# A change to a kernel

A Trainium2 kernel in Tile for eight cores. Each change is traced through the code before it is run; then its result is given, and at the end why.

## The inputs

From the reference program:

~~~python
D_MODEL = 2048
BATCH = 1
SEQ = 512
DEPTH = 1
D_MIX = D_MODEL
D_ATTN = D_MIX // 2
D_CONV = D_MIX - D_ATTN
ATTN_HEAD_DIM = 64
ATTN_VALUE_DIM = 2 * ATTN_HEAD_DIM
N_ATTN_HEADS = D_ATTN // ATTN_VALUE_DIM
QK_COLS = N_ATTN_HEADS * 2 * ATTN_HEAD_DIM
V_COLS = N_ATTN_HEADS * ATTN_VALUE_DIM
GLU_COLS = 2 * D_CONV
D_IN_PROJ = 2 * QK_COLS + V_COLS + GLU_COLS
CONV_WIDTH = 31
QUERY_BLOCK = 128
REL_BUCKETS = 32
REL_MAX_EXACT = REL_BUCKETS // 2
REL_MAX_DISTANCE = 128
PEER_HEADS = 8
PEER_N_KEYS = 128
PEER_N_EXPERTS = PEER_N_KEYS * PEER_N_KEYS
PEER_KEY_DIM = 256
PEER_HALF_DIM = PEER_KEY_DIM // 2
PEER_TOPK = 16
PEER_TOKEN_BLOCK = 128
LN_EPS = 1e-5
DEEPNORM_ALPHA = (2.0 * DEPTH) ** 0.25
DEEPNORM_BETA = (8.0 * DEPTH) ** -0.25
kernel_name = "hybrid_diffattn_conformer_peer_deepnorm"
_drawn_inputs = setup_float32
def setup_float32(seed: int = 0) -> dict:
    key = jax.random.key(0)
    ks = jax.random.split(key, 24)
    f32 = jnp.float32
    nrm = lambda k, shape: jax.random.normal(k, shape, f32)
    L = DEPTH
    return {
        "x": nrm(ks[0], (BATCH, SEQ, D_MODEL)),
        "w_in": nrm(ks[1], (L, D_MODEL, D_IN_PROJ)) * D_MODEL ** -0.5,
        "b_glu": 0.02 * nrm(ks[2], (L, GLU_COLS)),
        "conv_w": nrm(ks[3], (L, CONV_WIDTH, D_CONV)) * CONV_WIDTH ** -0.5,
        "conv_b": 0.02 * nrm(ks[4], (L, D_CONV)),
        "conv_ln_g": 1.0 + 0.02 * nrm(ks[5], (L, D_CONV)),
        "conv_ln_b": 0.02 * nrm(ks[6], (L, D_CONV)),
        "lambda_q1": 0.1 * nrm(ks[7], (L, ATTN_HEAD_DIM)),
        "lambda_k1": 0.1 * nrm(ks[8], (L, ATTN_HEAD_DIM)),
        "lambda_q2": 0.1 * nrm(ks[9], (L, ATTN_HEAD_DIM)),
        "lambda_k2": 0.1 * nrm(ks[10], (L, ATTN_HEAD_DIM)),
        "subln_g": 1.0 + 0.02 * nrm(ks[11], (L, ATTN_VALUE_DIM)),
        "rel_bias": 0.1 * nrm(ks[12], (REL_BUCKETS, N_ATTN_HEADS)),
        "w_out": nrm(ks[13], (L, D_MIX, D_MODEL)) * (D_MIX ** -0.5) * DEEPNORM_BETA,
        "ln1_g": 1.0 + 0.02 * nrm(ks[14], (L, D_MODEL)),
        "ln1_b": 0.02 * nrm(ks[15], (L, D_MODEL)),
        "peer_wq": nrm(ks[16], (L, D_MODEL, PEER_HEADS * PEER_KEY_DIM)) * D_MODEL ** -0.5,
        "peer_keys": nrm(ks[17], (L, PEER_HEADS, 2, PEER_N_KEYS, PEER_HALF_DIM)) * PEER_HALF_DIM ** -0.5,
        "peer_u": nrm(ks[18], (L, PEER_N_EXPERTS, D_MODEL)) * D_MODEL ** -0.5,
        "peer_v": nrm(ks[19], (L, PEER_N_EXPERTS, D_MODEL)) * DEEPNORM_BETA,
        "ln2_g": 1.0 + 0.02 * nrm(ks[20], (L, D_MODEL)),
        "ln2_b": 0.02 * nrm(ks[21], (L, D_MODEL)),
    }
def setup_float32(seed=0):
    import zlib
    import numpy as np
    out = dict(_drawn_inputs(seed))
    spreads = {}
    factors = {'b_glu': 2.91,
     'conv_ln_g': 2.832,
     'conv_ln_b': 3.117,
     'lambda_q2': 3.453,
     'lambda_k2': 5.172,
     'ln2_g': 8.247,
     'ln2_b': 7.945,
     'lambda_q1': 3.561,
     'lambda_k1': 4.627,
     'subln_g': 2.932}
    for name, (base, spread) in spreads.items():
        noise = np.random.default_rng([zlib.crc32(name.encode()), seed]).standard_normal(out[name].shape)
        drawn = base * np.exp(spread * noise) if base else spread * noise
        out[name] = __import__('jax').numpy.asarray(drawn.astype(out[name].dtype))
    for name, factor in factors.items():
        out[name] = (out[name] * factor).astype(out[name].dtype)
    return out
def setup_inputs():
    return {k: jnp.asarray(v).astype(jnp.bfloat16) for k, v in setup_float32(0).items()}
~~~

## The kernel

This version passes the check below.

~~~python
import math
import numpy as np
from concourse import mybir
import concourse.bass as bass
from concourse.kernels.custom_comms.mesh import tile_mesh_allgather_device, tile_mesh_alltoall_device
C8 = ("core_a", "core_b", "hbm")
BF = mybir.dt.bfloat16
HF = mybir.dt.float16
F32 = mybir.dt.float32
U32 = mybir.dt.uint32
ALU = mybir.AluOpType
ACT = mybir.ActivationFunctionType
AX = mybir.AxisListType
ALPHA = 2.0 ** 0.25
EPS = 1e-5
NEG = -1e30
G8 = [list(range(8))]
N_PE_T = 3
MB = mybir.EngineType
def input_shard_spec():
    return {
        "conv_w": (None, None, C8),
        "conv_b": (None, C8),
        "conv_ln_g": (None, C8),
        "conv_ln_b": (None, C8),
        "rel_bias": (None, C8),
        "w_out": (None, None, C8),
        "peer_wq": (None, None, C8),
        "peer_keys": (None, C8, None, None, None),
        "peer_u": (None, C8, None),
        "peer_v": (None, C8, None),
    }
def _bucket_onehot():
    j = np.arange(640)
    dist = 511 - j
    n = np.maximum(dist, 1).astype(np.float32)
    large = 16 + (np.log(n / 16) / math.log(8.0) * 16 + 1e-4).astype(np.int32)
    large = np.minimum(large, 31)
    b = np.where(dist < 16, np.maximum(dist, 0), large)
    oh = np.zeros((33, 640), np.float32)
    oh[b, j] = 1.0
    oh[:32, dist < 0] = 0.0
    oh[32, dist < 0] = 1.0
    return oh
def kernel(tc, ins, outs):
    nc = tc.nc
    out = outs[0]
    f16 = np.float16
    c_ident = nc.inline_tensor(np.eye(128).astype(f16), name="c_ident")
    c_blk = nc.inline_tensor((np.kron(np.eye(16), np.ones((8, 8))) / 2048.0).astype(np.float32), name="c_blk")
    c_iota = nc.inline_tensor(np.tile(np.arange(128).astype(f16), (128, 1)), name="c_iota")
    c_iota16 = nc.inline_tensor(np.tile(np.tile(np.repeat(np.arange(16), 16), 2).astype(f16), (128, 1)), name="c_iotas")
    c_oh = nc.inline_tensor(_bucket_onehot().astype(f16), name="c_oh")
    pid = nc.sync.partition_id()
    pida = nc.scalar.partition_id()
    V, S, PE, PL = nc.vector, nc.scalar, nc.tensor, nc.gpsimd
    with (
        tc.sbuf_pool(name="persist", bufs=1) as pp,
        tc.psum_pool(name="psum", bufs=1) as psp,
        tc.tile_pool(name="dram", bufs=1, space=bass.MemoryType.DRAM) as dp,
    ):
        NB = {"mm": 3, "tp": 2, "sm": 2, "g": 1}
        def bank(tag, shape=(128, 512), dt=F32):
            return psp.tile(list(shape), dt, name="b_" + tag, tag=tag, bufs=NB[tag])
        ut = [pp.tile([128, 16, 128], BF, name=f"ut{i}", tag=f"u{i}") for i in range(16)]
        x1T = pp.tile([128, 8, 2, 512], HF, name="x1T")
        wqs = pp.tile([128, 16, 256], BF, name="wqs")
        identb = pp.tile([128, 128], BF, name="identb")
        identh = pp.tile([128, 128], HF, name="identh")
        blk = pp.tile([128, 128], F32, name="blk")
        iota = pp.tile([128, 128], HF, name="iota")
        iotaX = pp.tile([128, 128, 16], HF, name="iotaX")
        iota16 = pp.tile([128, 2, 16, 16], HF, name="iota16")
        gb = pp.tile([128, 4, 256], BF, name="gb")
        cst = pp.tile([128, 8], F32, name="cst")
        keysT = pp.tile([128, 2, 128], BF, name="keysT")
        yn = pp.tile([128, 4, 256], HF, name="yn")
        V.memset(cst[:, 0:8], -0.5)
        with tc.sbuf_pool(name="ph1", bufs=1) as p1:
            xT = p1.tile([128, 16, 512], BF, name="xT")
            wsrc = ins["w_in"][0].rearrange("(k p) c -> p k c", p=128)
            offs = [4096, 3072, 0, 1024, 2048]
            w = [p1.tile([128, 16, 128], BF, name=f"w{i}", tag=f"w{i}") for i in range(5)]
            for lo, hi in ((0, 8), (8, 12), (12, 16)):
                nc.sync.dma_start_transpose(out=xT[:, lo:hi, :], in_=ins["x"][0, :, lo * 128:hi * 128])
            S.dma_start(out=identh[:], in_=c_ident[:, :])
            cwb = p1.tile([31, 128], BF, name="cwb")
            S.dma_start(out=cwb[:], in_=ins["conv_w"][0])
            vecs = p1.tile([128, 12], BF, name="vecs")
            vecf = p1.tile([128, 12], F32, name="vecf")
            def load_w(i, q, p):
                q.dma_start(out=w[i][:], in_=wsrc[:, :, bass.ds(p * 128 + offs[i], 128)])
            load_w(0, S, pida)
            load_w(1, S, pida)
            for i in range(2):
                S.dma_start(out=vecs[:, i:i + 1], in_=ins["b_glu"][0, bass.ds(pida * 128 + 1024 * i, 128)].unsqueeze(1))
            for i in range(2, 5):
                load_w(i, nc.sync, pid)
            cbz = p1.tile([128, 128], BF, name="cbz")
            PL.memset(cbz[:], 0.0)
            PL.dma_start(out=cbz[0:1, :], in_=ins["conv_b"][:, :])
            rbr = p1.tile([32, 1], BF, name="rbr")
            PL.dma_start(out=rbr[:], in_=ins["rel_bias"][:, :])
            oh = p1.tile([33, 640], HF, name="oh")
            PL.dma_start(out=oh[:], in_=c_oh[:, :])
            lamv = p1.tile([64, 4], BF, name="lamv")
            for i, nm in enumerate(("lambda_q1", "lambda_k1", "lambda_q2", "lambda_k2")):
                PL.dma_start(out=lamv[:, i:i + 1], in_=ins[nm][0].unsqueeze(1))
            for i, nm in enumerate(("conv_ln_g", "conv_ln_b", "subln_g")):
                PL.dma_start(out=vecs[:, 3 + i:4 + i], in_=ins[nm][0, 0:128].unsqueeze(1))
            onerow = p1.tile([128, 128], BF, name="onerow")
            ones = p1.tile([128, 128], F32, name="ones")
            hp = p1.tile([128, 544], HF, name="hp")
            q0 = p1.tile([128, 512], HF, name="q0")
            q1 = p1.tile([128, 512], HF, name="q1")
            wo = p1.tile([128, 16, 256], BF, name="wo")
            xo = p1.tile([128, 4, 256], BF, name="xo")
            kraw = p1.tile([128, 2, 128], BF, name="kraw")
            kT = p1.tile([128, 512], HF, name="kT")
            rbx = p1.tile([33, 128], BF, name="rbx")
            cb = p1.tile([128, 640], BF, name="cb")
            cbd = dp.tile([128 * 640], BF, name="cbd")
            TB = p1.tile([128, 512], BF, name="TB")
            diag = p1.tile([128, 31, 128], BF, name="diag", tag="diag")
            un = [p1.tile([128, 2048], BF, name=f"un{i}", tag=f"w{i}") for i in range(N_PE_T)]
            def load_un(i):
                nc.sync.dma_start(out=un[i][:], in_=ins["peer_u"][0, i * 128:(i + 1) * 128, :])
            def u_transpose(i):
                for hh in range(2):
                    ptu = bank("tp", (128, 8, 128), BF)
                    for k in range(8):
                        kk = hh * 8 + k
                        PE.transpose(ptu[:, k], un[i][:, kk * 128:(kk + 1) * 128], identb[:])
                    S.activation(ut[i][:, hh * 8:hh * 8 + 8], ptu[:], ACT.Copy)
            def rstd(dst, var, eps):
                PL.tensor_scalar(out=dst, in0=var, scalar1=eps, scalar2=None, op0=ALU.add)
                PL.tensor_tensor(out=dst, in0=dst, in1=cst[:, 0:dst.shape[1]], op=ALU.pow)
            with tc.manual_schedule(engines={MB.PE, MB.DVE, MB.Activation, MB.Pool, MB.SP}):
                V.memset(onerow[:], 0.0)
                V.memset(onerow[0:1, :], 1.0)
                V.memset(ones[:], 1.0)
                V.memset(hp[:, 0:30], 0.0)
                V.memset(rbx[32:33, :], NEG)
                PL.memset(q0[64:128, :], 0.0)
                PL.memset(q1[0:64, :], 0.0)
                V.tensor_copy(out=identb[:], in_=identh[:])
                pcw = bank("tp", (128, 32), BF)
                PE.transpose(pcw[:, 0:31], cwb[:], identb[0:31, 0:31])
                cwT = p1.tile([128, 31], F32, name="cwT")
                V.tensor_scalar(out=cwT[:], in0=pcw[:, 0:31], scalar1=0.5, scalar2=None, op0=ALU.mult)
                V.tensor_copy(out=rbx[0:32, :], in_=rbr[:].to_broadcast([32, 128]))
                for lo, n in ((0, 512), (512, 128)):
                    pb = bank("sm")
                    PE.matmul(pb[:, 0:n], rbx[:], oh[:, lo:lo + n], start=True, stop=True)
                    S.activation(cb[:, lo:lo + n], pb[:, 0:n], ACT.Copy)
                for j in range(31):
                    V.tensor_scalar(out=diag[:, j], in0=identb[:], scalar1=cwT[:, j:j + 1], scalar2=None, op0=ALU.mult)
                V.tensor_copy(out=vecf[:, 0:2], in_=vecs[:, 0:2])
                V.tensor_scalar(out=vecf[:, 1:2], in0=vecf[:, 1:2], scalar1=0.5, scalar2=None, op0=ALU.mult)
                V.tensor_copy(out=vecf[:, 3:6], in_=vecs[:, 3:6])
                V.tensor_scalar(out=vecf[:, 3:5], in0=vecf[:, 3:5], scalar1=0.5, scalar2=None, op0=ALU.mult)
                V.tensor_scalar(out=vecf[:, 5:6], in0=vecf[:, 5:6], scalar1=0.8, scalar2=None, op0=ALU.mult)
                prod = p1.tile([64, 2], F32, name="prod")
                lv = lamv[:].rearrange("p (a b) -> p a b", b=2)
                V.tensor_tensor(out=prod[:].unsqueeze(2), in0=lv[:, :, 0:1], in1=lv[:, :, 1:2], op=ALU.mult)
                nc.sync.dma_start(out=cbd[:].rearrange("(p f) -> p f", p=128), in_=cb[:])
                wov = ins["w_out"][0].rearrange("(k p) c -> p k c", p=128)
                nc.sync.dma_start(out=wo[:, 8:16], in_=wov[:, 8:16])
                nc.sync.dma_start(out=TB[:], in_=cbd[127:127 + 639 * 128].rearrange("(p f) -> p f", f=639)[:, 0:512])
                nc.sync.dma_start(out=wo[:, 0:8], in_=wov[:, 0:8])
                nc.sync.dma_start(out=xo[:], in_=ins["x"][0].rearrange("(q p) d -> p q d", p=128)[:, :, bass.ds(pid * 256, 256)])
                load_un(0)
                load_un(1)
                nc.sync.dma_start(out=wqs[:], in_=ins["peer_wq"][0].rearrange("(k p) c -> p k c", p=128))
                nc.sync.dma_start(out=kraw[:], in_=ins["peer_keys"][0, 0].rearrange("c n d -> n c d"))
                nc.sync.dma_start(out=blk[:], in_=c_blk[:, :])
                nc.sync.dma_start(out=iota[:], in_=c_iota[:, :])
                nc.sync.dma_start(out=iota16[:], in_=c_iota16[:, :].rearrange("p (c a b) -> p c a b", c=2, a=16))
                for i, nm in enumerate(("ln2_g", "ln2_b", "ln1_g", "ln1_b")):
                    nc.sync.dma_start(out=gb[:, i], in_=ins[nm][0].rearrange("(c f) -> c f", c=8).partition_broadcast(16))
                load_un(2)
                for i, (nm, lo) in enumerate((("ln1_g", 0), ("ln1_g", 128), ("ln1_b", 0), ("ln1_b", 128))):
                    nc.sync.dma_start(out=vecs[:, 6 + i:7 + i], in_=ins[nm][0, bass.ds(pid * 256 + lo, 128)].unsqueeze(1))
                pg = bank("mm")
                pa = bank("mm")
                for lo, hi in ((0, 8), (8, 12), (12, 16)):
                    for ps, i in ((pg, 0), (pa, 1)):
                        for k in range(lo, hi):
                            PE.matmul(ps[:], w[i][:, k, :], xT[:, k, :], start=(k == 0), stop=(k == 15))
                plam = bank("sm")
                PE.matmul(plam[:, 0:2], ones[0:64, :], prod[:], start=True, stop=True)
                th = p1.tile([128, 512], F32, name="th", tag="th")
                S.activation(th[:], pg[:], ACT.Tanh, bias=vecf[:, 1:2], scale=0.5)
                V.tensor_scalar(out=th[:], in0=th[:], scalar1=1.0, scalar2=None, op0=ALU.add)
                V.scalar_tensor_tensor(out=hp[:, 30:542], in0=pa[:], scalar=vecf[:, 0:1], in1=th[:], op0=ALU.add, op1=ALU.mult)
                elam = p1.tile([128, 2], F32, name="elam")
                S.activation(elam[:], plam[:, 0:2], ACT.Exp)
                nlam = p1.tile([128, 1], F32, name="nlam")
                V.tensor_tensor(out=nlam[:], in0=elam[:, 1:2], in1=elam[:, 0:1], op=ALU.subtract)
                V.tensor_scalar(out=nlam[:], in0=nlam[:], scalar1=-0.2, scalar2=None, op0=ALU.add)
                def proj(ps, i):
                    for k in range(16):
                        PE.matmul(ps[:], w[i][:, k, :], xT[:, k, :], start=(k == 0), stop=(k == 15))
                pq = bank("mm")
                proj(pq, 2)
                S.activation(q0[0:64, :], pq[0:64, :], ACT.Copy, scale=0.125)
                S.activation(q1[64:128, :], pq[64:128, :], ACT.Copy, scale=0.125)
                pk = bank("mm")
                proj(pk, 3)
                V.tensor_copy(out=kT[:], in_=pk[:])
                pc = bank("sm", (128, 4, 128))
                bs = p1.tile([128, 4, 6], F32, name="bs")
                def conv(t):
                    for j in range(31):
                        PE.matmul(pc[:, t], hp[:, t * 128 + j:t * 128 + j + 128], diag[:, j], start=(j == 0), stop=False)
                    PE.matmul(pc[:, t], onerow[:], cbz[:], start=False, stop=True)
                    V.bn_stats(out=bs[:, t], in_=pc[:, t])
                bsa = p1.tile([128, 8, 24], F32, name="bsa")
                mvc = p1.tile([128, 4, 2], F32, name="mvc")
                rsc = p1.tile([128, 4], F32, name="rsc")
                bsv = bsa[:].rearrange("p r (t s) -> p t r s", t=4)
                mixo = p1.tile([128, 512], HF, name="mixo")
                mixc = p1.tile([128, 8, 512], HF, name="mixc", tag="diag")
                def conv_ln():
                    for t in range(4):
                        V.bn_aggr(out=mvc[:, t], in_=bsv[:, t])
                    rstd(rsc[:], mvc[:, :, 1], EPS)
                def conv_act():
                    zc = p1.tile([128, 4, 128], HF, name="zc")
                    ptc = bank("tp", (128, 4, 128), HF)
                    for t in range(4):
                        V.tensor_scalar(out=zc[:, t], in0=pc[:, t], scalar1=mvc[:, t, 0:1], scalar2=rsc[:, t:t + 1], op0=ALU.subtract, op1=ALU.mult)
                        PE.transpose(ptc[:, t], zc[:, t], identh[:])
                    th2 = p1.tile([128, 512], F32, name="th2", tag="th")
                    zz = p1.tile([128, 512], F32, name="zz")
                    pcv = ptc[:].rearrange("p t f -> p (t f)")
                    for c in (slice(0, 256), slice(256, 512)):
                        V.tensor_scalar(out=zz[:, c], in0=pcv[:, c], scalar1=vecf[:, 3:4], scalar2=vecf[:, 4:5], op0=ALU.mult, op1=ALU.add)
                        S.activation(th2[:, c], pcv[:, c], ACT.Tanh, bias=vecf[:, 4:5], scale=vecf[:, 3:4])
                        V.scalar_tensor_tensor(out=mixo[:, c], in0=th2[:, c], scalar=1.0, in1=zz[:, c], op0=ALU.add, op1=ALU.mult)
                    tile_mesh_allgather_device(tc, mixc[:], mixo[:], "R p f -> S p R f", replica_groups=G8)
                pexp = p1.tile([128, 4, 2, 512], HF, name="pexp")
                zsum = p1.tile([128, 4, 2], F32, name="zsum")
                nmx = p1.tile([128, 4, 2], F32, name="nmx")
                vt = p1.tile([128, 4, 128], HF, name="vt")
                pv = bank("g", (128, 4, 128))
                rz = p1.tile([128, 4], F32, name="rz")
                sc1 = p1.tile([128, 4], F32, name="sc1")
                ez = p1.tile([128, 4], F32, name="ez")
                ss = p1.tile([128, 4], F32, name="ss")
                mixa = [p1.tile([128, 8, 256], HF, name=f"mixa{h}") for h in range(2)]
                PT = [None] * 4
                pts = [None] * 4
                po = [None] * 2
                def score(qb):
                    n = 128 * (qb + 1)
                    for c, qc in ((0, q0), (1, q1)):
                        ps = bank("mm")
                        PE.matmul(ps[:, 0:n], qc[:, qb * 128:(qb + 1) * 128], kT[:, 0:n], start=True, stop=False)
                        PE.matmul(ps[:, 0:n], identb[:], TB[:, 512 - n:512], start=False, stop=True)
                        V.tensor_reduce(out=nmx[:, qb, c:c + 1], in_=ps[:, 0:n], axis=AX.X, op=ALU.max, negate=True)
                        S.activation(pexp[:, qb, c, 0:n], ps[:, 0:n], ACT.Exp, bias=nmx[:, qb, c:c + 1], accum_out=zsum[:, qb, c:c + 1])
                def vproj(t):
                    for k in range(16):
                        PE.matmul(pv[:, t], xT[:, k, t * 128:(t + 1) * 128], w[4][:, k, :], start=(k == 0), stop=(k == 15))
                    S.activation(vt[:, t], pv[:, t], ACT.Copy)
                def att_p(qb):
                    n = 128 * (qb + 1)
                    sl = slice(qb, qb + 1)
                    V.reciprocal(out=rz[:, sl], in_=zsum[:, qb, 1:2])
                    V.scalar_tensor_tensor(out=sc1[:, sl], in0=zsum[:, qb, 0:1], scalar=nlam[:, 0:1], in1=rz[:, sl], op0=ALU.mult, op1=ALU.mult)
                    P = p1.tile([128, 512], HF, name="P", tag="P", bufs=2)
                    V.scalar_tensor_tensor(out=P[:, 0:n], in0=pexp[:, qb, 1, 0:n], scalar=sc1[:, sl], in1=pexp[:, qb, 0, 0:n], op0=ALU.mult, op1=ALU.add)
                    pts[qb] = bank("tp", (128, 512), HF)
                    for kb in range(qb + 1):
                        PE.transpose(pts[qb][:, kb * 128:(kb + 1) * 128], P[:, kb * 128:(kb + 1) * 128], identh[:])
                def att_t(qb):
                    n = 128 * (qb + 1)
                    PT[qb] = p1.tile([128, 512], HF, name=f"PT{qb}")
                    V.tensor_copy(out=PT[qb][:, 0:n], in_=pts[qb][:, 0:n])
                def att_b(qb):
                    if qb % 2 == 0:
                        po[qb // 2] = bank("sm", (128, 2, 128))
                    p_ = po[qb // 2][:, qb % 2]
                    for kb in range(qb + 1):
                        PE.matmul(p_, PT[qb][:, kb * 128:(kb + 1) * 128], vt[:, kb], start=(kb == 0), stop=(kb == qb))
                    junk = p1.tile([128, 128], F32, name="junk", tag="junk", bufs=2)
                    S.activation(junk[:], p_, ACT.Square, accum_out=ss[:, qb:qb + 1])
                def att_s(h):
                    hs = slice(2 * h, 2 * h + 2)
                    V.scalar_tensor_tensor(out=ez[:, hs], in0=zsum[:, hs, 0], scalar=EPS, in1=zsum[:, hs, 0], op0=ALU.mult, op1=ALU.mult)
                    V.scalar_tensor_tensor(out=ss[:, hs], in0=ss[:, hs], scalar=1.0 / 128, in1=ez[:, hs], op0=ALU.mult, op1=ALU.add)
                    PL.tensor_tensor(out=ss[:, hs], in0=ss[:, hs], in1=cst[:, 0:2], op=ALU.pow)
                def att_c(h):
                    pt2 = bank("tp", (128, 2, 128), HF)
                    for qb in (2 * h, 2 * h + 1):
                        on = p1.tile([128, 128], HF, name="on", tag="on", bufs=2)
                        V.tensor_scalar(out=on[:], in0=po[h][:, qb % 2], scalar1=ss[:, qb:qb + 1], scalar2=None, op0=ALU.mult)
                        PE.transpose(pt2[:, qb % 2], on[:], identh[:])
                    mo = p1.tile([128, 256], HF, name=f"mo{h}")
                    V.tensor_scalar(out=mo[:], in0=pt2[:].rearrange("p a b -> p (a b)"), scalar1=vecf[:, 5:6], scalar2=None, op0=ALU.mult)
                    tile_mesh_allgather_device(tc, mixa[h][:], mo[:], "R p f -> S p R f", replica_groups=G8)
                y = p1.tile([128, 4, 256], F32, name="y")
                bs2 = p1.tile([128, 4, 6], F32, name="bs2")
                mv1 = p1.tile([128, 4, 2], F32, name="mv1")
                rs1 = p1.tile([128, 4], F32, name="rs1")
                x1o = [p1.tile([128, 2, 256], HF, name=f"x1o{h}") for h in range(2)]
                bsa2 = [p1.tile([128, 8, 12], F32, name=f"bsa2{h}") for h in range(2)]
                pw = [None] * 4
                def wout_c(t):
                    pw[t] = bank("mm" if t < 3 else "g")
                    for k in range(8):
                        PE.matmul(pw[t][:, 0:256], mixc[:, k, t * 128:(t + 1) * 128], wo[:, 8 + k, :], start=(k == 0), stop=False)
                def wout_a(h):
                    for t in (2 * h, 2 * h + 1):
                        for k in range(8):
                            PE.matmul(pw[t][:, 0:256], mixa[h][:, k, (t % 2) * 128:(t % 2 + 1) * 128], wo[:, k, :], start=False, stop=(k == 7))
                        V.scalar_tensor_tensor(out=y[:, t], in0=pw[t][:, 0:256], scalar=1.0 / ALPHA, in1=xo[:, t], op0=ALU.mult, op1=ALU.add)
                        V.bn_stats(out=bs2[:, t], in_=y[:, t])
                    tile_mesh_allgather_device(tc, bsa2[h][:], bs2[:, 2 * h:2 * h + 2].rearrange("p t s -> p (t s)"), "R p f -> S p R f", replica_groups=G8)
                def ln1(h):
                    bv = bsa2[h][:].rearrange("p r (t s) -> p t r s", t=2)
                    for t in (2 * h, 2 * h + 1):
                        V.bn_aggr(out=mv1[:, t], in_=bv[:, t % 2])
                    rstd(rs1[:, 2 * h:2 * h + 2], mv1[:, 2 * h:2 * h + 2, 1], EPS / (ALPHA * ALPHA))
                    ptx = bank("tp", (128, 2, 2, 128), HF)
                    for t in (2 * h, 2 * h + 1):
                        V.tensor_scalar(out=yn[:, t], in0=y[:, t], scalar1=mv1[:, t, 0:1], scalar2=rs1[:, t:t + 1], op0=ALU.subtract, op1=ALU.mult)
                        for b in range(2):
                            PE.transpose(ptx[:, b, t % 2], yn[:, t, b * 128:(b + 1) * 128], identh[:])
                    for b in range(2):
                        V.tensor_scalar(out=x1o[h][:, b], in0=ptx[:, b].rearrange("p a f -> p (a f)"), scalar1=vecf[:, 6 + b:7 + b], scalar2=vecf[:, 8 + b:9 + b], op0=ALU.mult, op1=ALU.add)
                    tile_mesh_allgather_device(tc, x1T[:, :, :, h * 256:(h + 1) * 256], x1o[h][:], "R p b f -> S p R b f", replica_groups=G8)
                for t in range(4):
                    conv(t)
                    score(t)
                tile_mesh_allgather_device(tc, bsa[:], bs[:].rearrange("p t s -> p (t s)"), "R p f -> S p R f", replica_groups=G8)
                att_p(0)
                att_p(1)
                att_t(0)
                att_t(1)
                vproj(0)
                vproj(1)
                att_b(0)
                att_b(1)
                att_s(0)
                conv_ln()
                att_p(2)
                att_p(3)
                att_t(2)
                vproj(2)
                att_c(0)
                att_t(3)
                conv_act()
                vproj(3)
                att_b(2)
                att_b(3)
                att_s(1)
                u_transpose(0)
                att_c(1)
                for t in range(4):
                    wout_c(t)
                wout_a(0)
                V.tensor_copy(out=vecf[:, 6:10], in_=vecs[:, 6:10])
                wout_a(1)
                u_transpose(1)
                ln1(0)
                u_transpose(2)
                ln1(1)
                for c in range(2):
                    pk_ = bank("tp", (128, 128), BF)
                    PE.transpose(pk_[:], kraw[:, c], identb[:])
                    S.activation(keysT[:, c], pk_[:], ACT.Copy)
        x1 = x1T[:].rearrange("p r b f -> p (r b) f")
        with tc.sbuf_pool(name="ph2", bufs=1, reuse_waits="tile") as p2:
            q2 = p2.tile([128, 2, 512], HF, name="q2")
            he = p2.tile([128, 4, 16, 128], HF, name="he")
            vv = []
            def load_v(i):
                t_ = p2.tile([128, 2048], BF, name=f"vv{i}") if i < 4 else pp.tile([128, 2048], BF, name=f"vv{i}", tag=f"u{i - 4}")
                nc.sync.dma_start(out=t_[:], in_=ins["peer_v"][0, i * 128:(i + 1) * 128, :])
                vv.append(t_)
            sps = {}
            pkrs = {}
            def sub_scores(t):
                sps[t] = ps = bank("sm")
                for c in range(2):
                    PE.matmul(ps[:, c * 128:(c + 1) * 128], q2[:, c, t * 128:(t + 1) * 128], keysT[:, c], start=True, stop=True)
            def topk(t):
                ps = sps[t]
                def tl(shape, dt, name):
                    return p2.tile(shape, dt, name=name, tag=name, bufs=2)
                v12 = tl([128, 2, 16], F32, "v12")
                i12 = tl([128, 2, 16], U32, "i12")
                s2t = tl([128, 2, 128], F32, "s2t")
                for c in range(2):
                    sl = ps[:, c * 128:(c + 1) * 128]
                    V.max(out=v12[:, c, 0:8], in_=sl)
                    V.match_replace(out=s2t[:, c], in_to_replace=v12[:, c, 0:8], in_values=sl, imm_value=-3e38)
                    V.max_index(out=i12[:, c, 0:8], in_max=v12[:, c, 0:8], in_values=sl)
                    V.max(out=v12[:, c, 8:16], in_=s2t[:, c])
                    V.max_index(out=i12[:, c, 8:16], in_max=v12[:, c, 8:16], in_values=s2t[:, c])
                cand = tl([128, 16, 16], F32, "cand")
                V.tensor_tensor(out=cand[:], in0=v12[:, 0].unsqueeze(2).to_broadcast([128, 16, 16]), in1=v12[:, 1].unsqueeze(1).to_broadcast([128, 16, 16]), op=ALU.add)
                sc = tl([128, 16], F32, "sc")
                ci = tl([128, 16], U32, "ci")
                cf = cand[:].rearrange("p a b -> p (a b)")
                cand2 = tl([128, 256], F32, "cand2")
                V.max(out=sc[:, 0:8], in_=cf)
                V.match_replace(out=cand2[:], in_to_replace=sc[:, 0:8], in_values=cf, imm_value=-3e38)
                V.max_index(out=ci[:, 0:8], in_max=sc[:, 0:8], in_values=cf)
                V.max(out=sc[:, 8:16], in_=cand2[:])
                V.max_index(out=ci[:, 8:16], in_max=sc[:, 8:16], in_values=cand2[:])
                nm = tl([128, 2], F32, "nm")
                V.tensor_scalar(out=nm[:, 0:1], in0=sc[:, 0:1], scalar1=-0.5, scalar2=None, op0=ALU.mult)
                ee = tl([128, 2, 16], F32, "ee")
                S.activation(ee[:, 0], sc[:], ACT.Tanh, bias=nm[:, 0:1], scale=0.5)
                V.tensor_scalar(out=ee[:, 1], in0=ee[:, 0], scalar1=-1.0, scalar2=1.0, op0=ALU.mult, op1=ALU.add)
                V.reciprocal(out=ee[:, 1], in_=ee[:, 1])
                V.scalar_tensor_tensor(out=ee[:, 0], in0=ee[:, 0], scalar=1.0, in1=ee[:, 1], op0=ALU.add, op1=ALU.mult, accum_out=nm[:, 1:2])
                V.reciprocal(out=nm[:, 0:1], in_=nm[:, 1:2])
                pkr = tl([128, 3, 16], HF, "pkr")
                V.tensor_scalar(out=pkr[:, 0], in0=ee[:, 0], scalar1=nm[:, 0:1], scalar2=1.0 / ALPHA, op0=ALU.mult, op1=ALU.mult)
                ab = tl([128, 2, 16], U32, "ab")
                V.tensor_scalar(out=ab[:, 0], in0=ci[:], scalar1=4, scalar2=None, op0=ALU.logical_shift_right)
                V.tensor_scalar(out=ab[:, 1], in0=ci[:], scalar1=15, scalar2=None, op0=ALU.bitwise_and)
                abf = tl([128, 2, 16], HF, "abf")
                V.tensor_copy(out=abf[:], in_=ab[:])
                eq = tl([128, 2, 16, 16], HF, "eq")
                V.tensor_tensor(out=eq[:], in0=abf[:].unsqueeze(2).to_broadcast([128, 2, 16, 16]), in1=iota16[:], op=ALU.is_equal)
                V.tensor_tensor(out=eq[:], in0=eq[:], in1=i12[:].unsqueeze(3).to_broadcast([128, 2, 16, 16]), op=ALU.mult)
                with nc.allow_low_precision(reason="one nonzero term per sum, an integer below 128"):
                    V.tensor_reduce(out=pkr[:, 1:3], in_=eq[:].rearrange("p c a k -> p c k a"), axis=AX.X, op=ALU.add)
                pkrs[t] = pkr
            def send(t):
                pt3 = bank("tp", (128, 128), HF)
                PE.transpose(pt3[0:48, :], pkrs[t][:].rearrange("p c k -> p (c k)"), identh[:])
                pkt = p2.tile([48, 128], HF, name="pkt", tag="pkt", bufs=2)
                S.activation(pkt[:], pt3[0:48, :], ACT.Copy)
                pr = p2.tile([128, 3, 16], HF, name="pr", tag="pr", bufs=4)
                tile_mesh_alltoall_device(tc, pr[:], pkt[:].rearrange("q (s j) -> q s j", s=8), "R (c k) S j -> S (R k) c j", sizes={"c": 3}, replica_groups=G8)
                prs[t] = pr
            def onehots(t):
                pr = prs[t]
                def bc(c):
                    return pr[:, c].unsqueeze(1).to_broadcast([128, 128, 16])
                A = p2.tile([128, 128, 16], HF, name="A", tag="A", bufs=1)
                B = p2.tile([128, 128, 16], HF, name="B", tag="B", bufs=1)
                V.tensor_tensor(out=B[:], in0=iotaX[:], in1=bc(2), op=ALU.is_equal)
                V.tensor_tensor(out=A[:], in0=iotaX[:], in1=bc(1), op=ALU.is_equal)
                V.tensor_tensor(out=A[:], in0=A[:], in1=bc(0), op=ALU.mult)
                oneh[t] = (A, B, p2.tile([128, 8, 16, 16], HF, name="gs", tag="gs", bufs=2))
            def gmat(t, j4):
                A, B, gs = oneh[t]
                pgm = bank("g" if j4 == 2 else "tp")
                for jj in range(4):
                    PE.matmul(pgm[:, jj * 128:(jj + 1) * 128], B[:, :, j4 * 4 + jj], A[:, :, j4 * 4 + jj], start=True, stop=True)
                S.activation(gs[:].rearrange("p s i t -> p (s i) t")[:, :, j4 * 4:(j4 + 1) * 4], pgm[:].rearrange("p (t c) -> p c t", t=4), ACT.Copy)
            def gsend(t):
                gs = oneh[t][2]
                gr = p2.tile([128, 8, 256], HF, name="gr", tag="gr", bufs=2)
                tile_mesh_alltoall_device(tc, gr[:], gs[:].rearrange("p s i t -> p s (i t)"), replica_groups=G8)
                grs[t] = gr
            grs = {}
            oneh = {}
            prs = {}
            xr = p2.tile([128, 4, 256], HF, name="xr")
            def wq(h):
                for c in range(2):
                    ps = bank("mm")
                    for k in range(16):
                        PE.matmul(ps[:, 0:256], wqs[:, k, c * 128:(c + 1) * 128], x1[:, k, h * 256:(h + 1) * 256], start=(k == 0), stop=(k == 15))
                    S.activation(q2[:, c, h * 256:(h + 1) * 256], ps[:, 0:256], ACT.Copy)
            def umul(i):
                ps = bank("mm")
                for k in range(16):
                    PE.matmul(ps[:], ut[i][:, k, :], x1[:, k], start=(k == 0), stop=(k == 15))
                S.activation(he[:, :, i, :], ps[:].rearrange("p (t f) -> p t f", t=4), ACT.Gelu)
                if i < 12:
                    load_v(i + 4)
            with tc.manual_schedule(engines={MB.PE, MB.DVE, MB.Activation, MB.Pool, MB.SP}):
                tile_mesh_alltoall_device(tc, xr[:], yn[:], "R (S a) q f -> S (a R) q f", replica_groups=G8)
                for i in range(N_PE_T, 16):
                    nc.sync.dma_start_transpose(out=ut[i][:], in_=ins["peer_u"][0, i * 128:(i + 1) * 128, :])
                for i in range(4):
                    load_v(i)
                wq(0)
                sub_scores(0)
                sub_scores(1)
                wq(1)
                umul(0)
                topk(0)
                umul(1)
                umul(2)
                send(0)
                sub_scores(2)
                V.tensor_copy(out=iotaX[:], in_=iota[:].unsqueeze(2).to_broadcast([128, 128, 16]))
                topk(1)
                umul(3)
                umul(4)
                send(1)
                sub_scores(3)
                topk(2)
                umul(5)
                umul(6)
                send(2)
                topk(3)
                umul(7)
                umul(8)
                send(3)
                onehots(0)
                for t in range(4):
                    umul(9 + 2 * t)
                    for j4 in range(4):
                        gmat(t, j4)
                    gsend(t)
                    if t < 3:
                        onehots(t + 1)
                        umul(10 + 2 * t)
                for t in range(4):
                    V.tensor_tensor(out=xr[:, t], in0=xr[:, t], in1=gb[:, 2], op=ALU.mult)
                    V.tensor_tensor(out=xr[:, t], in0=xr[:, t], in1=gb[:, 3], op=ALU.add)
            def gate(t):
                hv = he[:, t].rearrange("p i (r j) -> p i r j", r=8)
                gv = grs[t][:].rearrange("p r (i j) -> p i r j", i=16)
                for q in range(4):
                    qs = slice(q * 4, q * 4 + 4)
                    V.tensor_tensor(out=hv[:, qs], in0=hv[:, qs], in1=gv[:, qs], op=ALU.mult)
            parts = {}
            def vmul(t, d4):
                if d4 == 0:
                    parts[t] = p2.tile([128, 2048], HF, name="part", tag="part", bufs=2)
                part = parts[t]
                ps = bank("mm")
                for i in range(16):
                    PE.matmul(ps[:], he[:, t, i, :], vv[i][:, d4 * 512:(d4 + 1) * 512], start=(i == 0), stop=(i == 15))
                if d4 % 2 == 0:
                    S.activation(part[:, d4 * 512:(d4 + 1) * 512], ps[:], ACT.Copy)
                else:
                    V.tensor_copy(out=part[:, d4 * 512:(d4 + 1) * 512], in_=ps[:])
            zs = {}
            def reduce(t):
                rec = p2.tile([128, 8, 256], HF, name="rec", tag="rec", bufs=2)
                tile_mesh_alltoall_device(tc, rec[:], parts[t][:].rearrange("p (c f) -> p c f", c=8), "R (S a) c f -> S (a c) R f", replica_groups=G8)
                z = p2.tile([128, 256], F32, name="z", tag="z", bufs=2)
                sz = p2.tile([128, 4], F32, name="sz", tag="sz", bufs=2)
                if t < 3:
                    r1 = p2.tile([128, 4, 256], F32, name="r1", tag="r1")
                    V.tensor_tensor(out=r1[:], in0=rec[:, 0:4], in1=rec[:, 4:8], op=ALU.add)
                    V.tensor_tensor(out=r1[:, 0:2], in0=r1[:, 0:2], in1=r1[:, 2:4], op=ALU.add)
                    V.tensor_tensor(out=r1[:, 0], in0=r1[:, 0], in1=r1[:, 1], op=ALU.add)
                    src = r1[:, 0]
                else:
                    pz = bank("sm")
                    for r in range(8):
                        PE.matmul(pz[:, 0:256], identh[:], rec[:, r], start=(r == 0), stop=(r == 7))
                    src = pz[:, 0:256]
                V.scalar_tensor_tensor(out=z[:], in0=src, scalar=1.0, in1=xr[:, t], op0=ALU.mult, op1=ALU.add, accum_out=sz[:, 0:1])
                zq = p2.tile([128, 256], F32, name="zq", tag="zq", bufs=2)
                S.activation(zq[:], z[:], ACT.Square, accum_out=sz[:, 1:2])
                zs[t] = (z, sz)
            def ln2(t):
                z, sz = zs[t]
                pst = bank("g")
                PE.matmul(pst[:, 0:2], blk[:], sz[:, 0:2], start=True, stop=True)
                mv = p2.tile([128, 4], F32, name="mv", tag="mv", bufs=2)
                V.tensor_copy(out=mv[:, 0:2], in_=pst[:, 0:2])
                V.tensor_tensor(out=mv[:, 2:3], in0=mv[:, 0:1], in1=mv[:, 0:1], op=ALU.mult)
                V.scalar_tensor_tensor(out=mv[:, 2:3], in0=mv[:, 1:2], scalar=EPS / (ALPHA * ALPHA), in1=mv[:, 2:3], op0=ALU.add, op1=ALU.subtract)
                PL.tensor_tensor(out=mv[:, 3:4], in0=mv[:, 2:3], in1=cst[:, 0:1], op=ALU.pow)
                zn = p2.tile([128, 256], HF, name="zn", tag="zn", bufs=2)
                V.tensor_scalar(out=zn[:], in0=z[:], scalar1=mv[:, 0:1], scalar2=mv[:, 3:4], op0=ALU.subtract, op1=ALU.mult)
                V.tensor_tensor(out=zn[:], in0=zn[:], in1=gb[:, 0], op=ALU.mult)
                fz = p2.tile([128, 256], BF, name="fz", tag="fz", bufs=2)
                V.tensor_tensor(out=fz[:], in0=zn[:], in1=gb[:, 1], op=ALU.add)
                fo = p2.tile([128, 8, 256], BF, name="fo", tag="fo", bufs=2)
                tile_mesh_allgather_device(tc, fo[:], fz[:], "R p f -> S p R f", replica_groups=G8)
                od = out[0, t * 128:(t + 1) * 128, :].rearrange("(r a) (c f) -> (a c) r f", r=8, c=8)
                nc.sync.dma_start(out=od, in_=fo[:])
            with tc.manual_schedule(engines={MB.PE, MB.Pool, MB.DVE, MB.Activation}):
                gate(0)
                for t in range(4):
                    for d4 in range(4):
                        if d4 == 2:
                            if t < 3:
                                gate(t + 1)
                            if t > 0:
                                reduce(t - 1)
                        if d4 == 3 and t > 0:
                            ln2(t - 1)
                        vmul(t, d4)
                reduce(3)
                ln2(3)
~~~

## The check

Each version is built for the chip and then run in the instruction-level simulator with its race detector on. The run must end, and the outputs must be finite and agree with the reference within bounds. A version can fail by a data race, a semaphore race, a deadlock, NaN or inf, wrong values, a read of memory that it has not written, or a refusal by the build. The simulator fills memory that was never written with NaN and refuses most reads of bytes that still belong to an earlier tile. Tile gives a tile its slot at its first write; tiles of one tag take their slots in the order in which the code first writes them, while other ready work may be reordered; a deadlock over slots is found when the kernel is built.

## Change 1, to the kernel above

~~~diff
--- before.py
+++ after.py
@@ -198,16 +198,6 @@
                 nlam = p1.tile([128, 1], F32, name="nlam")
                 V.tensor_tensor(out=nlam[:], in0=elam[:, 1:2], in1=elam[:, 0:1], op=ALU.subtract)
                 V.tensor_scalar(out=nlam[:], in0=nlam[:], scalar1=-0.2, scalar2=None, op0=ALU.add)
-                def proj(ps, i):
-                    for k in range(16):
-                        PE.matmul(ps[:], w[i][:, k, :], xT[:, k, :], start=(k == 0), stop=(k == 15))
-                pq = bank("mm")
-                proj(pq, 2)
-                S.activation(q0[0:64, :], pq[0:64, :], ACT.Copy, scale=0.125)
-                S.activation(q1[64:128, :], pq[64:128, :], ACT.Copy, scale=0.125)
-                pk = bank("mm")
-                proj(pk, 3)
-                V.tensor_copy(out=kT[:], in_=pk[:])
                 pc = bank("sm", (128, 4, 128))
                 bs = p1.tile([128, 4, 6], F32, name="bs")
                 def conv(t):
@@ -239,6 +229,22 @@
                         S.activation(th2[:, c], pcv[:, c], ACT.Tanh, bias=vecf[:, 4:5], scale=vecf[:, 3:4])
                         V.scalar_tensor_tensor(out=mixo[:, c], in0=th2[:, c], scalar=1.0, in1=zz[:, c], op0=ALU.add, op1=ALU.mult)
                     tile_mesh_allgather_device(tc, mixc[:], mixo[:], "R p f -> S p R f", replica_groups=G8)
+                for t in range(4):
+                    conv(t)
+                tile_mesh_allgather_device(tc, bsa[:], bs[:].rearrange("p t s -> p (t s)"), "R p f -> S p R f", replica_groups=G8)
+                def proj(ps, i, lo, hi):
+                    for k in range(lo, hi):
+                        PE.matmul(ps[:], w[i][:, k, :], xT[:, k, :], start=(k == 0), stop=(k == 15))
+                pq = bank("mm")
+                proj(pq, 2, 0, 16)
+                S.activation(q0[0:64, :], pq[0:64, :], ACT.Copy, scale=0.125)
+                S.activation(q1[64:128, :], pq[64:128, :], ACT.Copy, scale=0.125)
+                conv_ln()
+                pk = bank("mm")
+                proj(pk, 3, 0, 5)
+                conv_act()
+                proj(pk, 3, 5, 16)
+                V.tensor_copy(out=kT[:], in_=pk[:])
                 pexp = p1.tile([128, 4, 2, 512], HF, name="pexp")
                 zsum = p1.tile([128, 4, 2], F32, name="zsum")
                 nmx = p1.tile([128, 4, 2], F32, name="nmx")
@@ -331,35 +337,35 @@
                     for b in range(2):
                         V.tensor_scalar(out=x1o[h][:, b], in0=ptx[:, b].rearrange("p a f -> p (a f)"), scalar1=vecf[:, 6 + b:7 + b], scalar2=vecf[:, 8 + b:9 + b], op0=ALU.mult, op1=ALU.add)
                     tile_mesh_allgather_device(tc, x1T[:, :, :, h * 256:(h + 1) * 256], x1o[h][:], "R p b f -> S p R b f", replica_groups=G8)
-                for t in range(4):
-                    conv(t)
-                    score(t)
-                tile_mesh_allgather_device(tc, bsa[:], bs[:].rearrange("p t s -> p (t s)"), "R p f -> S p R f", replica_groups=G8)
+                score(0)
+                vproj(0)
+                score(1)
+                vproj(1)
                 att_p(0)
+                score(2)
+                vproj(2)
+                att_t(0)
                 att_p(1)
-                att_t(0)
+                score(3)
+                vproj(3)
                 att_t(1)
-                vproj(0)
-                vproj(1)
                 att_b(0)
+                att_p(2)
                 att_b(1)
                 att_s(0)
-                conv_ln()
-                att_p(2)
+                att_t(2)
                 att_p(3)
-                att_t(2)
-                vproj(2)
+                att_b(2)
+                att_t(3)
+                wout_c(0)
                 att_c(0)
-                att_t(3)
-                conv_act()
-                vproj(3)
-                att_b(2)
                 att_b(3)
                 att_s(1)
+                wout_c(1)
+                wout_c(2)
+                att_c(1)
+                wout_c(3)
                 u_transpose(0)
-                att_c(1)
-                for t in range(4):
-                    wout_c(t)
                 wout_a(0)
                 V.tensor_copy(out=vecf[:, 6:10], in_=vecs[:, 6:10])
                 wout_a(1)
@@ -378,7 +384,7 @@
             vv = []
             def load_v(i):
                 t_ = p2.tile([128, 2048], BF, name=f"vv{i}") if i < 4 else pp.tile([128, 2048], BF, name=f"vv{i}", tag=f"u{i - 4}")
-                nc.sync.dma_start(out=t_[:], in_=ins["peer_v"][0, i * 128:(i + 1) * 128, :])
+                PL.dma_start(out=t_[:], in_=ins["peer_v"][0, i * 128:(i + 1) * 128, :])
                 vv.append(t_)
             sps = {}
             pkrs = {}
@@ -435,7 +441,7 @@
             def send(t):
                 pt3 = bank("tp", (128, 128), HF)
                 PE.transpose(pt3[0:48, :], pkrs[t][:].rearrange("p c k -> p (c k)"), identh[:])
-                pkt = p2.tile([48, 128], HF, name="pkt", tag="pkt", bufs=2)
+                pkt = p2.tile([48, 128], HF, name="pkt", tag="pkt", bufs=4)
                 S.activation(pkt[:], pt3[0:48, :], ACT.Copy)
                 pr = p2.tile([128, 3, 16], HF, name="pr", tag="pr", bufs=4)
                 tile_mesh_alltoall_device(tc, pr[:], pkt[:].rearrange("q (s j) -> q s j", s=8), "R (c k) S j -> S (R k) c j", sizes={"c": 3}, replica_groups=G8)
@@ -476,44 +482,44 @@
                 for k in range(16):
                     PE.matmul(ps[:], ut[i][:, k, :], x1[:, k], start=(k == 0), stop=(k == 15))
                 S.activation(he[:, :, i, :], ps[:].rearrange("p (t f) -> p t f", t=4), ACT.Gelu)
-                if i < 12:
-                    load_v(i + 4)
             with tc.manual_schedule(engines={MB.PE, MB.DVE, MB.Activation, MB.Pool, MB.SP}):
                 tile_mesh_alltoall_device(tc, xr[:], yn[:], "R (S a) q f -> S (a R) q f", replica_groups=G8)
                 for i in range(N_PE_T, 16):
                     nc.sync.dma_start_transpose(out=ut[i][:], in_=ins["peer_u"][0, i * 128:(i + 1) * 128, :])
-                for i in range(4):
-                    load_v(i)
                 wq(0)
                 sub_scores(0)
                 sub_scores(1)
                 wq(1)
+                topk(0)
                 umul(0)
-                topk(0)
                 umul(1)
-                umul(2)
                 send(0)
                 sub_scores(2)
-                V.tensor_copy(out=iotaX[:], in_=iota[:].unsqueeze(2).to_broadcast([128, 128, 16]))
                 topk(1)
+                umul(2)
                 umul(3)
-                umul(4)
                 send(1)
                 sub_scores(3)
                 topk(2)
+                umul(4)
                 umul(5)
-                umul(6)
                 send(2)
                 topk(3)
+                V.tensor_copy(out=iotaX[:], in_=iota[:].unsqueeze(2).to_broadcast([128, 128, 16]))
+                umul(6)
                 umul(7)
+                send(3)
+                for i in range(4):
+                    load_v(i)
                 umul(8)
-                send(3)
                 onehots(0)
                 for t in range(4):
                     umul(9 + 2 * t)
                     for j4 in range(4):
                         gmat(t, j4)
                     gsend(t)
+                    for i in range(4 + 3 * t, 7 + 3 * t):
+                        load_v(i)
                     if t < 3:
                         onehots(t + 1)
                         umul(10 + 2 * t)
~~~

### Trace

1. Hunks in order.
   - (a) `proj`, pq and pk leave their place before conv.
   - (b) They return after four `conv(t)` calls and the `bsa` allgather. pk is split 0..5 and 5..16 around `conv_act()`, with `conv_ln()` before it. Tags mm, sm, tp, th and diag are touched.
   - (c) Score, vproj and the att_* stages are reordered. `wout_c` is spread out, touching mm, tp, sm and g.
   - (d) `load_v` issues from `PL` instead of `nc.sync`.
   - (e) `pkt` gets 4 bufs.
   - (f) `load_v` leaves `umul`. Calls 0..3 follow `send(3)`, and three calls follow each `gsend(t)`. topk and umul are regrouped, and the iotaX copy moves later.

2. Names in (b). `conv_ln` uses `bsv`, `mvc` and `rsc`; `conv_act` uses `pc`, `mixo` and `mixc`. All are created above the new calls. `vecf[:, 3:5]` is written near the top of the block. `mixc` shares tag diag, whose last reader is conv(3), already issued on PE. These close.

3. Can splitting pk lose its partial sum? `start=(k == 0)` occurs only at k=0 and `stop` at 15. Between the halves PE writes only `ptc`, a tp tile in another bank. The Trainium skill's PSUM page says `first_mm` clears only its own bank's bits, so the k=5..15 products add.

4. Bank order, phase 1.
   - sm: pb, pb, plam, pc, po0, po1. po1 is first written in att_b(2), and pc's last read is in conv_act, far earlier. po0 and po1 then hold both slots, and att_c(0) and att_c(1) read them.
   - tp, up to att_c(1): pcw, ptc, pts0, pts1, pts2, pts3, pt2, pt2. pts2 needs att_t(0), pts3 needs att_t(1), the first pt2 needs att_t(2) and the second needs att_t(3). Each stands earlier in the code.
   - mm: pg, pa, pq, pk, eight score tiles, then pw0..2. The score tiles are drained by Exp before wout_c.
   - g: pv, then pw3. vproj(3) and its copy precede wout_c(3).

   No cycle here.

5. Data order, phase 1. att_b(0) needs PT0 and vt 0; att_b(3) needs PT3 and vt 0..3. att_t(3) comes before att_b(3), and all vproj calls precede att_b(0). wout_c(0) reads mixc from the allgather in conv_act. `load_un(2)` on SP waits for the pq matmuls that free tag w2; those wait for nothing behind it on SP. Closed.

6. Phase 2, topk. sub_scores(2) reuses topk(0)'s sm bank and sub_scores(3) reuses topk(1)'s; both come after those calls. pkr has 2 bufs: topk(2) follows send(0), and topk(3) follows send(1). iotaX is written before onehots(0). Fine.

7. Space. `pkt` grows by 2 × 256 = 512 bytes. The persist tiles add to 101152 bytes.
   - q2, he and vv0..3: 34816.
   - topk tags: 2 × 4928 = 9856.
   - pkt 1024, pr 384, A and B 8192, gs and gr 16384, xr 2048.
   - part and rec 16384, z 2048, sz 64, r1 4096, zq 2048, mv 64.
   - zn and fz 2048, fo 8192.

   These make 107648, total 208800, against about 208 KiB. It fits by about 4,000 bytes.

8. load_v indices. `range(4 + 3 * t, 7 + 3 * t)` gives 4,5,6 at t=0, then 7,8,9, then 10,11,12, then 13,14,15. With 0..3 that is 16 entries in order, so `vv[i]` is right. vv4 takes tag u0 after umul(0). vv15 takes u11 after umul(11), issued at t=1. The ut slots raise no question. A plain same-dtype DMA from GpSimd is legal.

9. What else stands on the Pool queue near these loads? `gr` is tagged `bufs=2`, yet gsend is called four times before any `gate`. gr0 takes slot 0 and gr1 slot 1. gr2 must wait for the release of gr0, whose only reader is gate(0). gr3 must wait for gr1, read only by gate(1). Both gates are in the last block, so gsend(2) and gsend(3) stay pending into it.

10. Did the earlier order depend on a load behind those sends? There `load_v(i + 4)` sat in umul, with i at most 11. umul(11) runs at t=1, before gsend(2), and the load was on SP. Every vv load was therefore issued before the first send that waits on a gate.

11. Now loads 10..12 come after gsend(2) and 13..15 after gsend(3), on `PL`, whose order is fixed by `manual_schedule` with MB.Pool in its list. Follow gsend(2): it needs gate(0), which is first on DVE in the last block and needs `he` and gr0 only. No vv is needed, so gsend(2) proceeds and loads 10..12 go.

12. Follow gsend(3): it needs gate(1). On DVE the order is gate(0), the `V.tensor_copy` of vmul(0,1), then gate(1) at `d4 == 2`. That copy waits for PE's vmul(0,1), which follows vmul(0,0). Both loop `for i in range(16)` over `vv[i]`, so they need vv13, vv14 and vv15.

13. If gsend(3) holds Pool while it waits, the ring closes: load_v(13) behind gsend(3), gsend(3) on gate(1), gate(1) behind the vmul(0,1) copy, that copy on vv13. The Trainium skill's DMA page says that DMA engines do not wait on semaphores and that the wait happens on the issuing sequencer, so a pending send holds everything behind it on its queue.

14. The deciding line is the engine from which `tile_mesh_alltoall_device` issues its sends or its ready signals; its body is not printed. From Pool, the ring is certain on every schedule, since each link is fixed order or a data need. From SP or ACT, the Pool loads pass freely and the ring is absent.

15. Remaining places. p2 tiles over ph1 bytes carry release waits through `reuse_waits="tile"`. Loads 0..3 come after send(3), which waits for no gate. The four pkt slots only loosen waits.

16. Weighing: arithmetic, banks, indices and space all close. The one open fault is the slot cycle through gr1, gate(1) and vv13..15, created by putting the last three loads behind gsend(3) on one fixed queue. It depends on Pool issuing part of the exchange. The forecast is a deadlock found at build; otherwise a pass, in which the riskiest access would be vmul's read of vv13..15, closed by the tile's load wait.

Verdict before the run: it deadlocks (chance of passing: 38 in 100).

### Result

The version deadlocked.

~~~text
concourse.bass_interp.DeadlockException: Deadlock detected!
Tile gr_1724 (needed by I-1726, InstRemoteDMABroadcastHostgenTriggerAnt from custom_comms/mesh.py::135) is waiting for a slot of tag 'gr' (without tag= or offset=, a tile's tag is its name) of pool 'ph2' (bufs=2); all of that tag's slots are held by gr_1566, gr_1645.
If the tiles on a line above must be live at the same time, raise bufs= for their tag or give some of them another tag.
Core 0, ins I-1727, InstRegisterAlu from custom_comms/mesh.py::135 deadlocked waiting for instruction I-1726, InstRemoteDMABroadcastHostgenTriggerAnt from custom_comms/mesh.py::135 to start in instruction I-1727
Core 0, ins I-1729, InstRemoteDMABroadcastHostgenTriggerAnt from custom_comms/mesh.py::144 deadlocked waiting for instruction I-1726, InstRemoteDMABroadcastHostgenTriggerAnt from custom_comms/mesh.py::135 to complete in instruction I-1729
Core 0, ins I-1729, InstRemoteDMABroadcastHostgenTriggerAnt from custom_comms/mesh.py::144 deadlocked waiting for instruction I-1727, InstRegisterAlu from custom_comms/mesh.py::135 to start in instruction I-1729
Core 0, ins I-1730, InstRemoteWaitInc from custom_comms/mesh.py::156 deadlocked waiting for instruction I-1729, InstRemoteDMABroadcastHostgenTriggerAnt from custom_comms/mesh.py::144 to complete in instruction I-1730
Core 0, ins I-1730, InstRemoteWaitInc from custom_comms/mesh.py::156 deadlocked waiting for instruction I-1726, InstRemoteDMABroadcastHostgenTriggerAnt from custom_comms/mesh.py::135 to start in instruction I-1730
Core 0, ins I-1732, InstDMACopy from kernel.py::387 deadlocked waiting for instruction I-1730, InstRemoteWaitInc from custom_comms/mesh.py::156 to start in instruction I-1732
Core 0, ins I-1734, InstDMACopy from kernel.py::387 deadlocked waiting for instruction I-1732, InstDMACopy from kernel.py::387 to start in instruction I-1734
[cut]
~~~

## Trying a fix

Steps 9, 12 and 13 found it. Spacing 79 is one `gsend`, so `gr_1724` is likely gr3, held out by `gr_1566` and `gr_1645`, gr1 and gr2; I-1732 and I-1734, line 387, are then likely load_v(13) and load_v(14). The message is cut. All vv loads must precede gsend(2).

~~~diff
--- before.py
+++ after.py
@@ -519,5 +519,5 @@
                         gmat(t, j4)
                     gsend(t)
-                    for i in range(4 + 3 * t, 7 + 3 * t):
+                    for i in range(4 + 6 * t, min(10 + 6 * t, 16)):
                         load_v(i)
                     if t < 3:
~~~

The ranges become 4..9 after gsend(0), 10..15 after gsend(1), then empty. vv15 takes u11, whose last reader umul(11) already stands before gsend(1), so no load waits for a gate. gsend(2) and gsend(3) then hold no vv load. No tile grows. The remaining risk is a fault that the build deadlock hid, such as a race in the reordered exchanges or the Pool loads. Chance of passing: 78 in 100.

The patched version passed the check.

The run confirms that loads ahead of the waiting sends end the deadlock, though not on a chip. The patch cures the fault. "All vv loads must precede gsend(2)" is too strong: `gate(0)` reads no `vv`, so loads 10 to 15 could stand between gsend(2) and gsend(3). The patch gives up the spread of three loads per send. The spacing of 79 covers one loop pass, with its umul, gmat and load calls, and not one `gsend` alone.

## Why change 1 failed

The rule that decides the case is a slot wait on a fixed queue: `gr` has `bufs=2`, so a send into it waits for the gate that frees a slot, and everything ordered behind it waits too. It comes from the queue order in the code and the slot wait in the message. Before the change the loads ran on `nc.sync`, all issued ahead of `gsend(1)` in the code. The build stops, so nothing reaches a chip.

On a chip. The build stops while the instructions are being ordered, so no program exists and nothing reaches a chip.

The trace in hindsight. The forecast of a deadlock was right. Steps 12 and 13 decided it, and both hold. Step 7's sums recount to 101152, 107648 and 208800, with about 4,000 bytes left. Step 14 rested on the unprinted body of `tile_mesh_alltoall_device`; the result settles that doubt, since the load copies wait for a part of the exchange to start. The patched version passed with the loads still on Pool, so it was their place behind the send, and not the queue alone, that closed the ring. That the fourth send is the one held remains likely, since the message gives no call number.

To carry over. When loads move onto a fixed-order queue that also carries sends into a slot-limited tag, find the reader that frees each slot and check whether that reader, or anything it waits for, including what stands ahead of it on its own queue, needs a load queued behind the waiting send.
